# A change to a kernel

A Trainium2 kernel in Tile. Each change is traced through the code before it is run; then its result is given, and at the end why.

## The inputs

From the reference program:

~~~python
D_MODEL = 1024
BATCH = 1
SEQ = 2048
DEPTH = 1
DEC_BATCH = 8
DEC_SEQ = 8
PAST_LEN = 4096
PAGE_SIZE = 128
MIX_W = D_MODEL
ATT_W = MIX_W // 2
MLSTM_W = MIX_W - ATT_W
HEAD_DIM = 64
N_HEADS = ATT_W // HEAD_DIM
N_KV_HEADS = 2
GQA_GROUP = N_HEADS // N_KV_HEADS
KV_W = N_KV_HEADS * HEAD_DIM
WINDOW = 128
BLOCK = WINDOW
M_HEADS = 4
M_HEAD_DIM = MLSTM_W // M_HEADS
CONV_W = 4
N_META = 16
META_PAD = BLOCK - N_META
D_FF = -(-8 * D_MODEL // (3 * 256)) * 256
IN_SPLITS = (ATT_W, KV_W, KV_W, MLSTM_W, MLSTM_W, MLSTM_W, M_HEADS, M_HEADS)
IN_W = sum(IN_SPLITS)
ALIBI_SLOPES = tuple(2.0 ** (-8.0 * (h + 1) / N_HEADS) for h in range(N_HEADS))
DEEPNORM_ALPHA = (2.0 * DEPTH) ** 0.25
DEEPNORM_BETA = (8.0 * DEPTH) ** -0.25
EPS = 1e-5
kernel_name = 'hymba_swa_sink_mlstm_deepnorm_step'
_first_inputs = setup_inputs
_narrow_inputs = setup_inputs
~~~

The reference program's inputs, by name, type and shape:

~~~text
x_prompt: float32 [1, 2048, 1024]
x_sample: float32 [8, 8, 1024]
cache_k: float32 [1, 8, 128, 2, 64]
cache_v: float32 [1, 8, 128, 2, 64]
state_conv: float32 [1, 8, 3, 512]
state_C: float32 [1, 8, 4, 128, 128]
state_n: float32 [1, 8, 4, 128]
state_m: float32 [1, 8, 4]
meta_tokens: float32 [16, 1024]
w_in: float32 [1, 1024, 2312]
w_conv: float32 [1, 4, 512]
b_conv: float32 [1, 512]
w_mq: float32 [1, 4, 128, 128]
w_mk: float32 [1, 4, 128, 128]
b_i: float32 [1, 4]
b_f: float32 [1, 4]
attn_sinks: float32 [1, 8]
g_attn: float32 [1, 512]
g_mlstm: float32 [1, 512]
w_out: float32 [1, 1024, 1024]
ln1_g: float32 [1, 1024]
ln1_b: float32 [1, 1024]
w_gate: float32 [1, 1024, 2816]
w_up: float32 [1, 1024, 2816]
w_down: float32 [1, 2816, 1024]
ln2_g: float32 [1, 1024]
ln2_b: float32 [1, 1024]
~~~

## The kernel

This version passes the check below. Parts that the changes do not touch are left out, as marked.

~~~python
from contextlib import ExitStack
import numpy as np
import concourse.bass as bass
import concourse.tile as tile
from concourse import mybir
from concourse._compat import with_exitstack
F32 = mybir.dt.float32
F32R = mybir.dt.float32r
I32 = mybir.dt.int32
AF = mybir.ActivationFunctionType
ALU = mybir.AluOpType
AX = mybir.AxisListType
D = 1024
KD = 8
SEQ = 2048
NM = 16
NS = 64
P0 = NM
S0 = NM + SEQ
T = S0 + NS
NCH = SEQ // 128
NFF = 22
NY = SEQ + NS
EPS = 1e-5
ALPHA = 2.0 ** 0.25
BIG = 1e30
TMW = 128 + 4 * 129 + 512
C_T, C_U, C_BD, C_ID, C_QS, C_US, C_MS, C_SEL, C_SS = 0, 256, 384, 512, 640, 644, 708, 772, 780
C_END = 782
Q_WC, Q_BC, Q_GA, Q_GM, Q_L1G, Q_L1B, Q_L2G, Q_L2B, Q_SS = 0, 16, 20, 24, 28, 36, 44, 52, 60
Q_END = 62
IN_GROUPS = [426, 426, 426, 426, 424]
FF_GROUPS = [424, 424, 424, 424, 416]
SLICES = [5, 5, 6, 6]
@with_exitstack
def tile_hymba(
    ctx: ExitStack,
    tc: tile.TileContext,
    xT, w1a, w1b, wo, wg, wu, wd, wmap, par, rows, ckT, cv, sC, smT, sconv, cst, tabs,
    yT, pk, pv, pconv, pS, pm, skT, sv, osconv, oS, osm,
):
    nc = tc.nc
    V, A, G, PE, SP = nc.vector, nc.scalar, nc.gpsimd, nc.tensor, nc.sync
    dram = ctx.enter_context(tc.tile_pool(name="dram", bufs=1, space=bass.MemoryType.DRAM))
    FM = dram.tile([128, 13, T], F32, name="FM")
    TM = dram.tile([NCH, 128, TMW], F32, name="TM")
    TMS = dram.tile([NS + NM, TMW], F32, name="TMS")
    GW = dram.tile([(NCH + 1) * 4, 2, 128], F32, name="GW")
    SGW = dram.tile([4, 136], F32, name="SGW")
    YD = dram.tile([128, KD, NY], F32, name="YD")
    cp = ctx.enter_context(tc.tile_pool(name="const", bufs=1))
    bp = ctx.enter_context(tc.tile_pool(name="bg", bufs=1))
    pg = ctx.enter_context(tc.tile_pool(name="pg", bufs=3, space=bass.MemoryType.PSUM))
    pb = ctx.enter_context(tc.tile_pool(name="pb", bufs=5, space=bass.MemoryType.PSUM))
    def gps(shape=None):
        return pg.tile(shape or [128, 512], F32, tag="g", name="gps")
    def bps(shape=None):
        return pb.tile(shape or [128, 512], F32, tag="b", name="bps")
    C = cp.tile([128, C_END], F32, name="C")
    Q = cp.tile([128, Q_END], F32, name="Q")
    R = cp.tile([128, 16], F32, name="R")
    one1 = cp.tile([1, 128], F32, name="one1")
    A.dma_start(out=C, in_=cst)
    A.dma_start(out=Q, in_=par)
    A.dma_start(out=R, in_=rows.to_broadcast([128, 16]))
    ident = C[:, C_ID:C_ID + 128]
    U = C[:, C_U:C_U + 128]
    sinks = R[:, 8:16]
    avg = cp.tile([128, 128], F32, name="avg")
    V.memset(avg, 1.0 / D)
    V.memset(one1, 1.0)
    NC4 = (NCH + 1) * 4
    At = cp.tile([128, NC4 + 4], F32, name="At")
    WK = cp.tile([128, NC4 + 4], F32, name="WK")
    ENM = cp.tile([128, NC4 + 4], F32, name="ENM")
    DEC = cp.tile([128, NC4], F32, name="DEC")
    Gt = cp.tile([128, NCH + 2, 8], F32, name="Gt")
    def hi_of(eng, out, src):
        if eng == "a":
            A.copy(out, src)
        elif eng == "p":
            G.tensor_scalar(out=out, in0=src, scalar1=1.0, scalar2=0.0, op0=ALU.mult, op1=ALU.add)
        else:
            V.tensor_copy(out, src)
    def split(eng, hi, lo, src):
        hi_of(eng, hi, src)
        V.tensor_tensor(out=lo, in0=src, in1=hi.bitcast(F32), op=ALU.subtract)
    def mm3(out, wh, wl, xh, xl, start, stop):
        PE.matmul(out, lhsT=wh, rhs=xh, start=start, stop=False)
        PE.matmul(out, lhsT=wh, rhs=xl, start=False, stop=False)
        PE.matmul(out, lhsT=wl, rhs=xh, start=False, stop=stop)
    def rsqrt(v, y, t):
        V.tensor_scalar(out=t.bitcast(I32), in0=v.bitcast(I32), scalar1=1, scalar2=None,
                        op0=ALU.logical_shift_right)
        V.tensor_scalar(out=y.bitcast(I32), in0=t.bitcast(I32), scalar1=-1.0,
                        scalar2=float(0x5F3759DF), op0=ALU.mult, op1=ALU.add)
        for _ in range(3):
            V.tensor_tensor(out=t, in0=v, in1=y, op=ALU.mult)
            V.scalar_tensor_tensor(out=t, in0=t, scalar=-0.5, in1=y, op0=ALU.mult, op1=ALU.mult)
            V.scalar_tensor_tensor(out=y, in0=t, scalar=1.5, in1=y, op0=ALU.add, op1=ALU.mult)
    flip = [0]
    with ExitStack() as s1:
        wp = s1.enter_context(tc.tile_pool(name="w1a", bufs=1, reuse_waits="tile"))
        xp = s1.enter_context(tc.tile_pool(name="x1a", bufs=2, reuse_waits="tile"))
        tp = s1.enter_context(tc.tile_pool(name="t1a", bufs=3, reuse_waits="tile"))
        def load_x(cols):
            raw = xp.tile([128, KD, 128], F32, tag="x", name="xr", bufs=8)
            hi = xp.tile([128, KD, 128], F32R, tag="x", name="xh", bufs=8)
            lo = xp.tile([128, KD, 128], F32R, tag="x", name="xl", bufs=8)
            n = 0
            for c0, w in cols:
                SP.dma_start(out=raw[:, :, n:n + w], in_=xT[:, :, c0:c0 + w])
                n += w
            split("a", hi[:, :, 0:n], lo[:, :, 0:n], raw[:, :, 0:n])
            return hi, lo, n
        tiles = [[(P0 + 128 * c, 128)] for c in range(NCH)] + [[(S0, NS), (0, NM)]]
        xs = {0: load_x(tiles[0])}
        wh, wl = [], []
        for k in range(KD):
            raw = wp.tile([128, 1160], F32, tag="w1r", name="w1r", bufs=3)
            hi = wp.tile([128, 1160], F32R, name=f"w1h{k}")
            lo = wp.tile([128, 1160], F32R, name=f"w1l{k}")
            SP.dma_start(out=raw, in_=w1a[:, k, :])
            split("a" if k % 2 else "p", hi, lo, raw)
            wh.append(hi)
            wl.append(lo)
        CUT = [(0, 392), (392, 384), (776, 384)]
        for i in range(NCH + 1):
            if i + 1 <= NCH:
                xs[i + 1] = load_x(tiles[i + 1])
            xh, xl, n = xs.pop(i)
            ps = []
            for c0, w in CUT:
                p = (gps if flip[0] % 8 < 3 else bps)()
                flip[0] += 1
                for k in range(KD):
                    mm3(p[0:n, 0:w], xh[:, k, 0:n], xl[:, k, 0:n], wh[k][:, c0:c0 + w],
                        wl[k][:, c0:c0 + w], k == 0, k == KD - 1)
                ps.append(p)
            pa, pbk, pc = ps
            st = tp.tile([128, TMW], F32, tag="st", name="st")
            vm = st[:, 128:128 + 516].rearrange("p (h e) -> p h e", e=129)
            sm = tp.tile([128, 2], F32, tag="sm", name="sm")
            V.tensor_reduce(out=sm[0:n], in_=pa[0:n, 0:128].rearrange("p (g d) -> p g d", g=2),
# ... lines 145 to 149 left out
            if i >= NCH - 1:
                vo = tp.tile([128, 128], F32, tag="vo", name="vo")
                A.copy(vo[0:n], pa[0:n, 0:128])
                if i == NCH - 1:
                    A.dma_start(out=pv, in_=vo)
                else:
                    A.dma_start(out=sv[120:128].rearrange("i s c -> s i c"), in_=vo[0:NS])
            if i < NCH:
                V.tensor_copy(Gt[:, 1 + i, :], pa[:, 128:136])
            else:
                V.memset(Gt[:, 0, :], 0.0)
                V.memset(Gt[:, NCH + 1, :], 0.0)
                V.tensor_copy(Gt[0:NS, NCH + 1, :], pa[0:NS, 128:136])
                V.tensor_copy(Gt[0:NM, 0, :], pa[NS:NS + NM, 128:136])
            G.memset(vm[:, :, 128:129], 1.0)
            A.copy(vm[0:n, 0:2, 0:128], pa[0:n, 136:392].rearrange("p (h e) -> p h e", h=2))
            V.tensor_copy(vm[0:n, 2:4, 0:128], pbk[0:n, 0:256].rearrange("p (h e) -> p h e", h=2))
            o = st[:, 644:1156]
            A.activation(out=o[0:n, 0:128], in_=pbk[0:n, 256:384], func=AF.Tanh, scale=0.5)
            A.activation(out=o[0:n, 128:512], in_=pc[0:n, 0:384], func=AF.Tanh, scale=0.5)
            G.tensor_scalar(out=o[0:n], in0=o[0:n], scalar1=0.5, scalar2=0.5, op0=ALU.mult, op1=ALU.add)
            if i < NCH:
                A.dma_start(out=TM[i], in_=st)
            else:
                A.dma_start(out=TMS, in_=st[0:n])
    def gates():
        N4 = NC4 + 4
        big = bp.tile([128, 8, 256], F32, tag="P", name="gsc")
        scr = big.rearrange("p a b -> p (a b)")
        used = [0]
        def tmp(w, p=128):
            o = used[0]
            used[0] += w
            assert used[0] <= 2048
            return scr[0:p, o:o + w]
        c3 = "p (c h) -> p c h"
        NCC = NCH + 2
        li, f, nf, e, u, d, ru, lf = (tmp(N4) for _ in range(8))
        def v3(x):
            return x.rearrange(c3, h=4)
        def bro(o):
            return R[:, o:o + 4].unsqueeze(1).to_broadcast([128, NCC, 4])
        V.tensor_tensor(out=v3(li), in0=Gt[:, :, 0:4], in1=bro(0), op=ALU.add)
        V.tensor_tensor(out=v3(f), in0=Gt[:, :, 4:8], in1=bro(4), op=ALU.add)
        V.scalar_tensor_tensor(out=nf, in0=f, scalar=-1.0, in1=f, op0=ALU.mult, op1=ALU.min)
        A.activation(out=e, in_=nf, func=AF.Exp)
        V.tensor_scalar(out=u, in0=e, scalar1=1.0, scalar2=None, op0=ALU.add)
# ... lines 197 to 200 left out
        V.tensor_tensor(out=d, in0=d, in1=u, op=ALU.add)
        V.scalar_tensor_tensor(out=lf, in0=f, scalar=0.0, in1=d, op0=ALU.min, op1=ALU.subtract)
        sl = slice(NC4, N4)
        Us = C[0:NS, C_US:C_US + NS]
# ... lines 205 to 223 left out
        V.tensor_copy(aTsb, aT[0:NC4, 0:128])
        V.tensor_tensor_scan(cm, aTsb, aTsb, -3e38, ALU.max, ALU.max)
        ab = tmp(2, NC4)
        V.tensor_copy(ab[:, 0:1], cm[:, 127:128])
        V.tensor_copy(ab[0:4, 0:1], cm[0:4, NM - 1:NM])
        V.tensor_copy(ab[:, 1:2], bT[0:NC4, 127:128])
        V.tensor_copy(ab[0:4, 1:2], bT[0:4, NM - 1:NM])
        idc = C[0:NC4, C_ID:C_ID + NC4]
        ra = bps()
# ... lines 233 to 241 left out
        for h in range(4):
            def st4(x):
                return x.rearrange("p (c h) -> p h c", h=4)[:, h, :]
            V.tensor_tensor_scan(st4(mend), st4(am), st4(bl), 0.0, ALU.max, ALU.add)
        V.memset(mg[:, 0:4], 0.0)
        V.tensor_copy(mg[:, 4:NC4], mend[:, 0:NC4 - 4])
        V.tensor_tensor(out=mg[:, NC4:2 * NC4], in0=mg[:, 0:NC4], in1=am, op=ALU.max)
        A.dma_start(out=pm, in_=mend[:, NC4 - 4:NC4])
        mc = bps()
# ... lines 251 to 253 left out
        gw = tmp(256, NC4)
        V.tensor_scalar(out=gw[:, 0:128], in0=cm, scalar1=mcs, scalar2=None, op0=ALU.max)
        A.activation(out=gw[:, 128:256], in_=gw[:, 0:128], func=AF.Exp, scale=-1.0, bias=mcs)
        A.dma_start(out=GW.rearrange("r g t -> r (g t)"), in_=gw)
# ... lines 258 to 270 left out
        for i in range(1, 8):
            V.tensor_tensor(out=cm3[:, :, i:i + 1], in0=cm3[:, :, i:i + 1], in1=cm3[:, :, i - 1:i], op=ALU.max)
        sm8 = tmp(8, 4)
        A.dma_start(out=sm8, in_=smT)
        sg = tmp(136, 4)
        mb8 = sm8.unsqueeze(2).to_broadcast([4, 8, 8])
        g3 = sg[:, 0:64].rearrange(s8, i=8)
        V.tensor_tensor(out=g3, in0=cm3, in1=mb8, op=ALU.max)
        w3 = sg[:, 64:128].rearrange(s8, i=8)
        V.tensor_tensor(out=w3, in0=mb8, in1=g3, op=ALU.subtract)
# ... lines 281 to 301 left out
    def t2k(tag, shape, bufs, dt=F32):
        return bp.tile(shape, dt, tag=tag, name=tag, bufs=bufs)
# ... lines 304 to 321 left out
    def att_rstd(o, w):
        sq = t2k("sq", [128, 512], 1)
        A.activation(out=sq[:, 0:w], in_=o[:, 0:w], func=AF.Square)
        yield
        return (yield from spread_rstd(sq, 128, w // 128, C[:, C_BD:C_BD + 128:64], 2, bps))
    def bg_attn(c):
        nk = NM + 128 if c == 0 else 256
        k0 = 0 if c == 0 else P0 + 128 * (c - 1)
        q0 = P0 + 128 * c
        npv = NM if c == 0 else 128
        qt = t2k("qt", [128, 4, 128], 2)
        kt = t2k("kt", [128, 256], 2)
        vt = t2k("vt", [128, 2, 128], 2)
        SP.dma_start(out=qt, in_=FM[:, 0:4, q0:q0 + 128])
        SP.dma_start(out=kt[:, 0:nk], in_=FM[:, 4, k0:k0 + nk])
        if c == 0:
            SP.dma_start(out=vt[0:NM, 0, :], in_=TMS[NS:NS + NM, 0:128])
        else:
            SP.dma_start(out=vt[:, 0, :], in_=TM[c - 1, :, 0:128])
        SP.dma_start(out=vt[:, 1, :], in_=TM[c, :, 0:128])
# ... lines 342 to 345 left out
        for tt in range(2):
# ... lines 347 to 351 left out
            for j in range(2):
                for g in range(2):
                    h = 4 * g + 2 * tt + j
                    V.tensor_tensor_reduce(Pt[:, h, 0:nk], s[g][:, j, 0:nk],
                                           C[:, C_T + 256 - nk:C_T + 256], 2.0 ** -(h + 1),
                                           sinks[:, h:h + 1], ALU.add, ALU.max,
                                           accum_out=mxs[:, h:h + 1])
            yield
# ... lines 360 to 372 left out
        halves = [(0, npv, 0), (nk - 128, 128, 1)]
        for c0, n, j in halves:
            ps = []
            for g in range(2):
                pt = bps()
                for t in range(4):
                    PE.transpose(pt[0:n, 128 * t:128 * t + 128], Pt[:, 4 * g + t, c0:c0 + n], ident)
                p = t2k("pt", [128, 512], 3)
                A.copy(p[0:n], pt[0:n])
                ps.append(p)
            yield
            for g in range(2):
# ... lines 385 to 394 left out
        SP.dma_start(out=YD[:, 0:4, 128 * c:128 * c + 128], in_=ys)
        yield
    state = {}
    def mlstm_tail(nd, n, enm, o, y0):
        dn = t2k("dn", [128, 64], 2)
        for j in range(2):
            V.tensor_copy(dn[0:n, 2 * j:2 * j + 2].unsqueeze(2), nd[j][0:n, :, 128:129])
        d4, r4 = dn[0:n, 0:4], dn[0:n, 4:8]
        V.scalar_tensor_tensor(out=r4, in0=d4, scalar=-1.0, in1=d4, op0=ALU.mult, op1=ALU.max)
        V.tensor_tensor(out=r4, in0=r4, in1=enm, op=ALU.max)
        V.reciprocal(out=r4, in_=r4)
        hh = t2k("hh", [128, 4, 128], 1)
        bs = dn[0:n, 32:56].rearrange("p (h s) -> p h s", h=4)
        mv = dn[0:n, 8:16].rearrange("p (h s) -> p h s", h=4)
        for h in range(4):
            V.scalar_tensor_tensor(out=hh[0:n, h, :], in0=nd[h // 2][0:n, h % 2, 0:128],
                                   scalar=dn[0:n, 4 + h:5 + h], in1=o[0:n, 128 * h:128 * h + 128],
                                   op0=ALU.mult, op1=ALU.mult)
        for h in range(4):
            V.bn_stats(out=bs[:, h, :], in_=hh[0:n, h, :])
        for h in range(4):
            V.bn_aggr(out=mv[:, h, :], in_=bs[:, h, :])
        ve, ry, tt = dn[0:n, 16:20], dn[0:n, 20:24], dn[0:n, 24:28]
        V.tensor_scalar(out=ve.unsqueeze(2), in0=mv[:, :, 1:2], scalar1=EPS, scalar2=None, op0=ALU.add)
        rsqrt(ve, ry, tt)
        for h in range(4):
            V.tensor_scalar(out=hh[0:n, h, :], in0=hh[0:n, h, :], scalar1=mv[:, h, 0:1],
                            scalar2=ry[:, h:h + 1], op0=ALU.subtract, op1=ALU.mult)
        yield
        tp = bps()
        for h in range(4):
            PE.transpose(tp[:, 128 * h:128 * h + n], hh[0:n, h, :], C[0:n, C_ID:C_ID + n])
        ys = t2k("ys", [128, 4, 128], 2)
        V.tensor_tensor(out=ys[:, :, 0:n], in0=tp.rearrange("p (h t) -> p h t", h=4)[:, :, 0:n],
                        in1=Q[:, Q_GM:Q_GM + 4].unsqueeze(2).to_broadcast([128, 4, n]), op=ALU.mult)
        SP.dma_start(out=YD[:, 4:8, y0:y0 + n], in_=ys[:, :, 0:n])
        yield
    def bg_meta():
        km = t2k("fm", [128, 4, 128], 2)
        vm = t2k("vmo", [128, 4, 129], 1)
        SP.dma_start(out=km[:, :, 0:NM], in_=FM[:, 9:13, 0:NM])
        SP.dma_start(out=vm[0:NM].rearrange("p h e -> p (h e)"), in_=TMS[NS:NS + NM, 128:644])
        wkv = t2k("wkv", [128, 4, 129], 1)
        G.tensor_tensor(out=wkv[0:NM], in0=vm[0:NM],
                        in1=WK[0:NM, 0:4].unsqueeze(2).to_broadcast([NM, 4, 129]), op=ALU.mult)
        kp = bps()
        for h in range(4):
            PE.transpose(kp[0:NM, 128 * h:128 * h + 128], km[:, h, 0:NM], ident)
        kk = t2k("ktm", [128, 4, 128], 1)
        A.copy(kk[0:NM].rearrange("p h k -> p (h k)"), kp[0:NM])
        S = t2k("S", [128, 4, 129], 2)
        for j in range(2):
            u = bps()
            for hh in range(2):
                h = 2 * j + hh
                PE.matmul(u[:, 129 * hh:129 * hh + 129], lhsT=kk[0:NM, h, :], rhs=wkv[0:NM, h, :],
                          start=True, stop=True)
            A.copy(S[:, 2 * j:2 * j + 2, :], u[:, 0:258].rearrange("p (h e) -> p h e", h=2))
        state["S"] = S
        yield
    def bg_ml(c):
        t0 = P0 + 128 * c
        r0 = 4 * (c + 1)
        qm = t2k("fm", [128, 4, 128], 2)
# ... lines 459 to 461 left out
        SP.dma_start(out=km, in_=FM[:, 9:13, t0:t0 + 128])
        SP.dma_start(out=qm, in_=FM[:, 5:9, t0:t0 + 128])
        SP.dma_start(out=gw.rearrange("p h g t -> p (h g t)"),
                     in_=GW[r0:r0 + 4].rearrange("r g t -> (r g t)").unsqueeze(0).to_broadcast([128, 1024]))
        SP.dma_start(out=vmo, in_=TM[c, :, 128:TMW])
# ... lines 467 to 491 left out
        S = state["S"]
        Sn = t2k("S", [128, 4, 129], 2)
        nd = []
        for j in range(2):
# ... lines 496 to 506 left out
            for hh in range(2):
                h = 2 * j + hh
                PE.matmul(x[:, hh, 0:129], lhsT=qs[:, h, :], rhs=S[:, h, :], start=True, stop=False)
                PE.matmul(x[:, hh, 0:129], lhsT=gm[:, h, :], rhs=vm[:, h, :], start=False, stop=True)
            nd.append(x[:, :, 0:129])
            yield
        state["S"] = Sn
        if c == NCH - 1:
            SP.dma_start(out=pS, in_=Sn)
        yield from mlstm_tail(nd, 128, ENM[:, r0:r0 + 4], o, 128 * c)
    def bg_sample_attn():
# ... lines 518 to 520 left out
        SP.dma_start(out=qt, in_=FM[:, 0:4, S0:T])
        SP.dma_start(out=kt, in_=FM[:, 4, S0:T])
        SP.dma_start(out=vt[0:NS], in_=TMS[0:NS, 0:128])
# ... lines 524 to 528 left out
        for hf in range(2):
# ... lines 530 to 539 left out
            for g in range(2):
                pr = slice(64 * g, 64 * g + 64)
                tb = t2k("pt", [128, 192], 3)
                SP.dma_start(out=tb, in_=tabs[:, 2 * g + hf, :])
                s = bps()
                sn = bps()
                lq = qr2[pr, 128 * hf:128 * hf + 128]
                PE.matmul(s, lhsT=lq, rhs=ckt[pr].rearrange("p n s -> p (n s)"), start=True, stop=True)
                PE.matmul(sn[:, 0:NS], lhsT=lq, rhs=kt[pr, :], start=True, stop=True)
                X = t2k("P", [128, 192], 1)
                qsc = C[:, C_SS + g:C_SS + g + 1]
# ... lines 551 to 558 left out
                snk = Q[:, Q_SS + g:Q_SS + g + 1]
                V.tensor_reduce(out=m[:, 0:1], in_=X, axis=AX.X, op=ALU.max)
                V.tensor_tensor(out=m[:, 0:1], in0=m[:, 0:1], in1=snk, op=ALU.max)
                V.tensor_scalar(out=m[:, 1:2], in0=m[:, 0:1], scalar1=-1.0, scalar2=None, op0=ALU.mult)
                A.activation(out=X, in_=X, func=AF.Exp, bias=m[:, 1:2], accum_out=m[:, 2:3])
# ... lines 564 to 573 left out
                yield
                oc = o[pr, 128 * hf:128 * hf + 128]
                PE.matmul(oc, lhsT=vt[0:NS, pr], rhs=ps[0:NS, 128:256], start=True, stop=False,
                          skip_group_check=True)
                for n in range(4):
# ... lines 579 to 590 left out
        SP.dma_start(out=YD[:, 0:4, SEQ:NY], in_=ys[:, :, 0:NS])
        yield
    def bg_sample_ml():
        qm = t2k("fm", [128, 4, NS], 2)
        km = t2k("fm", [128, 4, NS], 2)
        sg = t2k("gw", [128, 4, 136], 1)
        vmo = t2k("vmo", [128, 1028], 1)
        SP.dma_start(out=km, in_=FM[:, 9:13, S0:T])
        SP.dma_start(out=qm, in_=FM[:, 5:9, S0:T])
        SP.dma_start(out=sg.rearrange("p h t -> p (h t)"),
                     in_=SGW.rearrange("h t -> (h t)").unsqueeze(0).to_broadcast([128, 544]))
        SP.dma_start(out=vmo[0:NS], in_=TMS[0:NS, 128:TMW])
# ... lines 603 to 642 left out
            G.tensor_tensor(out=we[0:NS], in0=wkv[0:NS, h, :].unsqueeze(1).to_broadcast([NS, 8, 129]),
                            in1=C[0:NS, C_SEL:C_SEL + 8].unsqueeze(2).to_broadcast([NS, 8, 129]), op=ALU.mult)
            for n0, n1 in ((0, 3), (3, 6), (6, 8)):
                w = (n1 - n0) * 129
                u = bps()
                PE.matmul(u[:, 0:w], lhsT=kk[0:NS, h, :], rhs=we[0:NS, n0:n1, :].rearrange("p n e -> p (n e)"),
                          start=True, stop=True)
                for n in range(n0, n1):
                    V.scalar_tensor_tensor(out=S[:, n, :], in0=S[:, n, :],
                                           scalar=sg[:, h, 128 + n:129 + n],
                                           in1=u[:, 129 * (n - n0):129 * (n - n0) + 129],
                                           op0=ALU.mult, op1=ALU.add)
            SP.dma_start(out=oS[:, :, h, :], in_=S)
            yield
        yield from mlstm_tail([x[:, :, 0:129] for x in nd], NS, ENM[0:NS, ks], o, SEQ)
    queue = [(NM, 1, bg_meta())]
    for c in range(NCH):
        queue.append((P0 + 128 * (c + 1), 10, bg_attn(c)))
        queue.append((P0 + 128 * (c + 1), 8, bg_ml(c)))
    queue.append((T, 14, bg_sample_attn()))
    queue.append((T, 12, bg_sample_ml()))
    done = [0]
    ready = [0]
    def bg_step():
        while done[0] < len(queue) and queue[done[0]][0] <= ready[0]:
            try:
                next(queue[done[0]][2])
                return True
            except StopIteration:
                done[0] += 1
        return False
    def bg_drain(col):
        while done[0] < len(queue) and queue[done[0]][0] <= col:
            if not bg_step():
                break
    def steps_to(col):
        n = 0
        for i in range(done[0], len(queue)):
            n += queue[i][1]
            if queue[i][0] >= col:
                break
        return n
    credit = [0.0]
    def pace(rate):
        credit[0] += rate
        while credit[0] >= 1.0:
            credit[0] -= 1.0
            if not bg_step():
                credit[0] = 0.0
                break
    with ExitStack() as s1:
        wp = s1.enter_context(tc.tile_pool(name="w1b", bufs=1, reuse_waits="tile"))
        xp = s1.enter_context(tc.tile_pool(name="x1b", bufs=1, reuse_waits="tile"))
        tp = s1.enter_context(tc.tile_pool(name="t1b", bufs=1, reuse_waits="tile"))
        MT = [5, 6, 7, 8, 0, 1, 2, 3, 4]
        wh, wl = {}, {}
        def load_w(m):
            raw = wp.tile([128, KD, 128], F32, tag="wbr", name="wbr", bufs=2)
            hi = wp.tile([128, KD, 128], F32R, name=f"wbh{m}")
            lo = wp.tile([128, KD, 128], F32R, name=f"wbl{m}")
            SP.dma_start(out=raw, in_=w1b[:, m, :].rearrange("p (k j) -> p k j", j=128))
            split("p" if m % 2 else "a", hi, lo, raw)
            wh[m], wl[m] = hi, lo
        xg = {}
        def load_xg(g, k):
            c0 = sum(IN_GROUPS[:g])
            w = IN_GROUPS[g]
            raw = xp.tile([128, 426], F32, tag="x", name="xr", bufs=20)
            hi = xp.tile([128, 426], F32R, tag="x", name="xh", bufs=20)
            lo = xp.tile([128, 426], F32R, tag="x", name="xl", bufs=20)
            SP.dma_start(out=raw[:, 0:w], in_=xT[:, k, c0:c0 + w])
            split("a", hi[:, 0:w], lo[:, 0:w], raw[:, 0:w])
            xg[g, k] = (hi, lo)
        for k in range(KD):
            load_xg(0, k)
            if k < 2:
                load_w(MT[k])
        mapr = wp.tile([128, 8, 128], F32, name="mapr")
        ext = {}
        for g, w in enumerate(IN_GROUPS):
            c0 = sum(IN_GROUPS[:g])
            wp_ = w if g < 4 else w - NS
            def conv(h):
                e, es = ext[g, h]
                z = tp.tile([128, 426], F32, tag="cz", name="cz", bufs=2)
                th = tp.tile([128, 426], F32, tag="ct", name="ct", bufs=1)
                runs = [(z[:, 0:wp_], lambda j: e[:, j:j + wp_])]
                if es is not None:
                    runs.append((z[:, wp_:w].rearrange("p (n i) -> p n i", i=8), lambda j: es[:, :, j:j + 8]))
                for o, src in runs:
                    V.tensor_scalar(out=o, in0=src(0), scalar1=Q[:, Q_WC + 4 * h:Q_WC + 4 * h + 1],
                                    scalar2=Q[:, Q_BC + h:Q_BC + h + 1], op0=ALU.mult, op1=ALU.add)
                    for j in range(1, 4):
                        V.scalar_tensor_tensor(out=o, in0=src(j), scalar=Q[:, Q_WC + 4 * h + j:Q_WC + 4 * h + j + 1],
                                               in1=o, op0=ALU.mult, op1=ALU.add)
                A.activation(out=th[:, 0:w], in_=z[:, 0:w], func=AF.Tanh, scale=0.5)
                V.scalar_tensor_tensor(out=z[:, 0:w], in0=th[:, 0:w], scalar=1.0, in1=z[:, 0:w],
                                       op0=ALU.add, op1=ALU.mult)
                return z
            def maps(h, cc):
                for j in range(2):
                    p = gps()
                    m = 4 * j + h
                    PE.matmul(p[:, 0:w], lhsT=mapr[:, m, :], rhs=cc[:, 0:w], start=True, stop=True)
                    ev = tp.tile([128, 426], F32, tag="ev", name="ev", bufs=4)
                    A.activation(out=ev[:, 0:w], in_=p[:, 0:w], func=AF.Copy,
                                 scale=0.5 if j == 0 else 0.5 * 128.0 ** -0.5)
                    A.dma_start(out=FM[:, 5 + 4 * j + h, c0:c0 + w], in_=ev[:, 0:w])
            conved = {}
            for idx, m in enumerate(MT):
                if g == 0 and idx + 2 < len(MT):
                    load_w(MT[idx + 2])
                if g == 0 and idx == 3:
                    SP.dma_start(out=mapr, in_=wmap)
                if g == 0 and idx == 2:
                    gates()
                p = gps()
                for k in range(KD):
                    xh, xl = xg[g, k]
                    mm3(p[:, 0:w], wh[m][:, k, :], wl[m][:, k, :], xh[:, 0:w], xl[:, 0:w], k == 0, k == KD - 1)
                if m < 4:
                    ev = tp.tile([128, 426], F32, tag="ev", name="ev", bufs=4)
                    A.activation(out=ev[:, 0:w], in_=p[:, 0:w], func=AF.Copy, scale=C[:, C_QS + m:C_QS + m + 1])
                    A.dma_start(out=FM[:, m, c0:c0 + w], in_=ev[:, 0:w])
                elif m == 4:
                    ev = tp.tile([128, 426], F32, tag="ev", name="ev", bufs=4)
                    A.copy(ev[:, 0:w], p[:, 0:w])
                    A.dma_start(out=FM[:, 4, c0:c0 + w], in_=ev[:, 0:w])
                    if g == 4:
                        A.dma_start(out=pk, in_=ev[:, S0 - 128 - c0:S0 - c0])
                        A.dma_start(out=skT[:, :, 120:128],
                                    in_=ev[:, S0 - c0:T - c0].rearrange("p (n i) -> p n i", i=8))
                else:
                    h = m - 5
                    e = tp.tile([128, 429], F32, tag="ext", name="ext", bufs=5)
                    if g == 0:
                        V.memset(e[:, 0:3], 0.0)
                    else:
                        pw = IN_GROUPS[g - 1]
                        V.tensor_copy(e[:, 0:3], ext[g - 1, h][0][:, pw:pw + 3])
                    A.copy(e[:, 3:3 + wp_], p[:, 0:wp_])
                    es = None
                    if g == 4:
                        es = tp.tile([128, 8, 11], F32, tag="exs", name="exs", bufs=4)
                        A.dma_start(out=es[:, :, 0:3], in_=sconv[:, h])
                        A.copy(es[:, :, 3:11], p[:, wp_:w].rearrange("p (n i) -> p n i", i=8))
                        A.dma_start(out=pconv[:, h, :], in_=e[:, wp_:wp_ + 3])
                        A.dma_start(out=osconv[:, h], in_=es[:, :, 8:11])
                    ext[g, h] = (e, es)
                    conved[h] = conv(h)
                if idx >= 4 and idx < 8:
                    maps(idx - 4, conved.pop(idx - 4))
                left = (4 - g) * 9 + 8 - idx
                want = steps_to(min(P0 + 512, ready[0]))
                if g > 1:
                    pace(steps_to(P0 + 512) / (left + 1.0))
            if g + 1 < 5:
                for k in range(KD):
                    load_xg(g + 1, k)
            ready[0] = c0 + w
    SP.dma_start(out=skT[:, :, 0:120], in_=ckT[:, :, 8:128])
    SP.dma_start(out=sv[0:120], in_=cv[8:128])
    with ExitStack() as s2:
        fp = s2.enter_context(tc.tile_pool(name="ffn", bufs=1, reuse_waits="tile"))
        def wtile(src, n, eng):
            raw = fp.tile([128, 8, 128], F32, tag="w", name="wr", bufs=8)
            hi = fp.tile([128, 8, 128], F32R, tag="w", name="wh", bufs=8)
            lo = fp.tile([128, 8, 128], F32R, tag="w", name="wl", bufs=8)
            SP.dma_start(out=raw[:, 0:n], in_=src.rearrange("p (k j) -> p k j", j=128))
            split("a", hi[:, 0:n], lo[:, 0:n], raw[:, 0:n])
            return hi, lo
        wc = [0]
        def weng():
            wc[0] += 1
            return "p" if wc[0] % 3 == 0 else "a"
        def ftmp():
            return fp.tile([128, 424], F32, tag="ft", name="ft", bufs=5)
        def xpair():
            return tuple(fp.tile([128, 424], F32R, tag="xy", name=n, bufs=23) for n in ("xyh", "xyl"))
        def load_y(g):
            c0, w = sum(FF_GROUPS[:g]), FF_GROUPS[g]
            out = []
            for k in range(KD):
                raw = fp.tile([128, 424], F32, tag="xy", name="yr", bufs=23)
                SP.dma_start(out=raw[:, 0:w], in_=YD[:, k, c0:c0 + w])
                h, l = xpair()
                split("a", h[:, 0:w], l[:, 0:w], raw[:, 0:w])
                out.append((h, l))
            return out
        def load_z(g):
            c0, w = sum(FF_GROUPS[:g]), FF_GROUPS[g]
            out = []
            for k in range(KD):
                z = fp.tile([128, 424], F32, tag="z", name="z", bufs=16)
                SP.dma_start(out=z[:, 0:w], in_=xT[:, k, P0 + c0:P0 + c0 + w])
                out.append(z)
            return out
        def add_to(s, z, m, w):
            if m == 1:
                G.tensor_tensor(out=s[:, 0:w], in0=z[0][:, 0:w], in1=z[1][:, 0:w], op=ALU.add)
            elif m > 1:
                G.tensor_tensor(out=s[:, 0:w], in0=s[:, 0:w], in1=z[m][:, 0:w], op=ALU.add)
        def out_proj(z, y, w):
            s = fp.tile([128, 424], F32, tag="zs", name="zs", bufs=2)
            for m in range(KD):
                h, l = wtile(wo[:, m, :], 8, weng())
                p = gps()
                for k in range(KD):
                    mm3(p[:, 0:w], h[:, k, :], l[:, k, :], y[k][0][:, 0:w], y[k][1][:, 0:w], k == 0, k == KD - 1)
                V.scalar_tensor_tensor(out=z[m][:, 0:w], in0=z[m][:, 0:w], scalar=ALPHA, in1=p[:, 0:w],
                                       op0=ALU.mult, op1=ALU.add)
                add_to(s, z, m, w)
            return s
        def norm(z, w, s):
            mu = gps()
            PE.matmul(mu[:, 0:w], lhsT=avg, rhs=s[:, 0:w], start=True, stop=True)
            q = ftmp()
            for k in range(KD):
                V.tensor_tensor(out=z[k][:, 0:w], in0=z[k][:, 0:w], in1=mu[:, 0:w], op=ALU.subtract)
                if k == 0:
                    A.activation(out=q[:, 0:w], in_=z[k][:, 0:w], func=AF.Square)
                else:
                    t = ftmp()
                    A.activation(out=t[:, 0:w], in_=z[k][:, 0:w], func=AF.Square)
# ... lines 867 to 869 left out
        def ln1(z, w, s, out):
            ry = yield from norm(z, w, s)
            for k in range(KD):
                zk = z[k][:, 0:w]
                V.tensor_tensor(out=zk, in0=zk, in1=ry[:, 0:w], op=ALU.mult)
                A.activation(out=zk, in_=zk, func=AF.Identity, scale=Q[:, Q_L1G + k:Q_L1G + k + 1],
                             bias=Q[:, Q_L1B + k:Q_L1B + k + 1])
                h, l = xpair()
                split("p", h[:, 0:w], l[:, 0:w], zk)
                out.append((h, l))
            yield
        def ln2(z, g, s):
            c0, w = sum(FF_GROUPS[:g]), FF_GROUPS[g]
            ry = yield from norm(z, w, s)
            for k in range(KD):
                zk = z[k][:, 0:w]
                V.tensor_tensor(out=zk, in0=zk, in1=ry[:, 0:w], op=ALU.mult)
                A.activation(out=zk, in_=zk, func=AF.Identity, scale=Q[:, Q_L2G + k:Q_L2G + k + 1],
                             bias=Q[:, Q_L2B + k:Q_L2B + k + 1])
                A.dma_start(out=yT[:, k, c0:c0 + w], in_=zk)
            yield
        def gate_up(j, x, w):
            ps = []
            for src in (wg, wu):
                h, l = wtile(src[:, j, :], 8, weng())
                p = gps()
                for k in range(KD):
                    mm3(p[:, 0:w], h[:, k, :], l[:, k, :], x[k][0][:, 0:w], x[k][1][:, 0:w], k == 0, k == KD - 1)
                ps.append(p)
            pgt, pu = ps
            t = ftmp()
            hr = fp.tile([128, 424], F32, tag="h", name="hr", bufs=19)
            hh = fp.tile([128, 424], F32R, tag="h", name="hh", bufs=19)
            hl = fp.tile([128, 424], F32R, tag="h", name="hl", bufs=19)
# ... lines 904 to 906 left out
            V.scalar_tensor_tensor(out=hr[:, 0:w], in0=t[:, 0:w], scalar=0.5, in1=pu[:, 0:w],
                                   op0=ALU.mult, op1=ALU.mult)
            split("a", hh[:, 0:w], hl[:, 0:w], hr[:, 0:w])
            return hh, hl
        def down(z, h, s, w, zs):
            j0 = sum(SLICES[:s])
            n = SLICES[s]
            for m in range(KD):
                wh_, wl_ = wtile(wd[:, m, 128 * j0:128 * (j0 + n)], n, weng())
                p = gps()
                for k in range(n):
                    mm3(p[:, 0:w], wh_[:, k, :], wl_[:, k, :], h[k][0][:, 0:w], h[k][1][:, 0:w], k == 0, k == n - 1)
                zm = z[m][:, 0:w]
                V.scalar_tensor_tensor(out=zm, in0=zm, scalar=ALPHA if s == 0 else 1.0, in1=p[:, 0:w],
                                       op0=ALU.mult, op1=ALU.add)
                if zs is not None:
                    add_to(zs, z, m, w)
                yield
        NG = len(FF_GROUPS)
        ends = [P0 + sum(FF_GROUPS[:g + 1]) for g in range(NG)]
        ready[0] = T
        def need(g):
            e = ends[g]
            if e > S0:
                return T
            return P0 + -(-(e - P0) // 128) * 128
        bg_drain(need(0))
        z = load_z(0)
# ... lines 935 to 937 left out
        for n in (8, 4, 0):
            next(ln)
            for _ in range(n):
                bg_step()
        pend = None
        for g in range(NG):
            w = FF_GROUPS[g]
            last = g == NG - 1
            rate = 0.0 if last else steps_to(need(g + 1)) / 60.0
            j = 0
            for s, n in enumerate(SLICES):
                hs = []
                for i in range(n):
                    hs.append(gate_up(j, x1, w))
                    j += 1
                    if pend is not None and j in (2, 3):
                        next(pend)
                    pace(2 * rate)
                ln = None
                if s == len(SLICES) - 1 and not last:
                    bg_drain(need(g + 1))
                    zn = load_z(g + 1)
                    yn = load_y(g + 1)
                    xn = []
                    ln = ln1(zn, FF_GROUPS[g + 1], out_proj(zn, yn, FF_GROUPS[g + 1]), xn)
                    next(ln)
                zs = None
                if s == len(SLICES) - 1:
                    zs = fp.tile([128, 424], F32, tag="zs", name="zs", bufs=2)
                for m, _ in enumerate(down(z, hs, s, w, zs)):
                    if ln is not None and m in (3, 4):
                        next(ln)
                    pace(rate)
            pend = ln2(z, g, zs)
            next(pend)
            if not last:
                z, x1 = zn, xn
# ... lines 975 to 1005 left out
def _layout(x):
    f = {n: np.asarray(a) for n, a in x.items()}
    cat = np.concatenate
    X = cat([f["meta_tokens"], f["x_prompt"][0], f["x_sample"].reshape(NS, D)], 0)
    def feat(w):
        return w.reshape(-1, 128, w.shape[1]).transpose(1, 0, 2)
    def mtile(w):
        k, m = w.shape
        return w.reshape(k // 128, 128, m // 128, 128).transpose(1, 2, 0, 3).reshape(128, m // 128, k)
    w = f["w_in"][0]
    q, k, v, c, vm, o, gi, gf = np.split(w, np.cumsum([512, 128, 128, 512, 512, 512, 4]), 1)
    perm = cat([np.arange(64) + 64 * h for t in range(4) for h in (t, 4 + t)])
    out = {}
    out["xT"] = feat(X.T)
    out["w1a"] = feat(cat([v, gi, gf, vm, o], 1))
    out["w1b"] = mtile(cat([q[:, perm], k, c], 1))
    wo = f["w_out"][0]
    out["wo"] = mtile(cat([wo[perm], wo[512:]], 0))
    out["wg"], out["wu"], out["wd"] = (mtile(f[n][0]) for n in ("w_gate", "w_up", "w_down"))
    out["wmap"] = cat([f["w_mq"][0], f["w_mk"][0]], 0).transpose(1, 0, 2)
    def col(a):
        return a.reshape(-1, 128).T
    sk = f["attn_sinks"][0]
    pr = np.arange(128)
# ... lines 1030 to 1041 left out
_INS = ["xT", "w1a", "w1b", "wo", "wg", "wu", "wd", "wmap", "par", "rows", "ckT", "cv", "sC", "smT", "sconv",
        "cst", "tabs"]
_OUTS = [("yT", (128, KD, NY)), ("pk", (128, 128)), ("pv", (128, 128)), ("pconv", (128, 4, 3)),
         ("pS", (128, 4, 129)), ("pm", (1, 4)), ("skT", (128, 8, 128)), ("sv", (128, 8, 128)),
         ("osconv", (128, 4, 8, 3)), ("oS", (128, 8, 4, 129)), ("osm", (4, 8))]
def kernel(**inputs):
# ... lines 1048 to 1052 left out
    for name in _INS:
        a = lay[name]
        arrays[f"in_{name}"] = a
        args.append(nc.dram_tensor(f"in_{name}", a.shape, mybir.dt.from_np(a.dtype), kind="ExternalInput").ap())
    for name, shape in _OUTS:
        args.append(nc.dram_tensor(f"out_{name}", shape, F32, kind="ExternalOutput").ap())
# ... lines 1059 to 1082 left out
~~~

## The check

Each version is built for the chip and then run in the instruction-level simulator with its race detector on. The run must end, and the outputs must be finite and agree with the reference within bounds. A version can fail by a data race, a semaphore race, a deadlock, NaN or inf, wrong values, a read of memory that it has not written, or a refusal by the build. The simulator fills memory that was never written with NaN and refuses most reads of bytes that still belong to an earlier tile. Tile gives a tile its slot at its first write; tiles of one tag take their slots in the order in which the code first writes them, while other ready work may be reordered; a deadlock over slots is found when the kernel is built.

## Change 1, to the kernel above

~~~diff
--- before.py
+++ after.py
@@ -49,7 +49,9 @@
     SGW = dram.tile([4, 136], F32, name="SGW")
     YD = dram.tile([128, KD, NY], F32, name="YD")
     cp = ctx.enter_context(tc.tile_pool(name="const", bufs=1))
-    bp = ctx.enter_context(tc.tile_pool(name="bg", bufs=1))
+    early = ExitStack()
+    ep = early.enter_context(tc.tile_pool(name="early", bufs=1, side="right", reuse_waits="tile"))
+    bp = None
     pg = ctx.enter_context(tc.tile_pool(name="pg", bufs=3, space=bass.MemoryType.PSUM))
     pb = ctx.enter_context(tc.tile_pool(name="pb", bufs=5, space=bass.MemoryType.PSUM))
     def gps(shape=None):
@@ -99,14 +101,38 @@
             V.scalar_tensor_tensor(out=t, in0=t, scalar=-0.5, in1=y, op0=ALU.mult, op1=ALU.mult)
             V.scalar_tensor_tensor(out=y, in0=t, scalar=1.5, in1=y, op0=ALU.add, op1=ALU.mult)
     flip = [0]
+    MT = [5, 6, 7, 8, 0, 1, 2, 3, 4]
+    NEARLY = 4
+    wbh, wbl, xg, b1 = {}, {}, {}, {}
+    s1b = ExitStack()
+    wep = s1b.enter_context(tc.tile_pool(name="w1b0", bufs=1, reuse_waits="tile"))
+    def load_w(i):
+        m = MT[i]
+        pl, pr = (wep, ep) if i < NEARLY else (b1["w"], b1["w"])
+        raw = pr.tile([128, KD, 128], F32, tag="wbr", name="wbr", bufs=1 if i < NEARLY else 2)
+        hi = pl.tile([128, KD, 128], F32R, name=f"wbh{m}")
+        lo = pl.tile([128, KD, 128], F32R, name=f"wbl{m}")
+        SP.dma_start(out=raw, in_=w1b[:, m, :].rearrange("p (k j) -> p k j", j=128))
+        split("p" if i % 2 else "a", hi, lo, raw)
+        wbh[m], wbl[m] = hi, lo
+    def load_xg(g, k):
+        c0 = sum(IN_GROUPS[:g])
+        w = IN_GROUPS[g]
+        pl, nb = (ep, 18) if g == 0 else (b1["x"], 20)
+        raw = pl.tile([128, 426], F32, tag="x", name="xr", bufs=nb)
+        hi = pl.tile([128, 426], F32R, tag="x", name="xh", bufs=nb)
+        lo = pl.tile([128, 426], F32R, tag="x", name="xl", bufs=nb)
+        SP.dma_start(out=raw[:, 0:w], in_=xT[:, k, c0:c0 + w])
+        split("a", hi[:, 0:w], lo[:, 0:w], raw[:, 0:w])
+        xg[g, k] = (hi, lo)
     with ExitStack() as s1:
         wp = s1.enter_context(tc.tile_pool(name="w1a", bufs=1, reuse_waits="tile"))
         xp = s1.enter_context(tc.tile_pool(name="x1a", bufs=2, reuse_waits="tile"))
-        tp = s1.enter_context(tc.tile_pool(name="t1a", bufs=3, reuse_waits="tile"))
+        tp = s1.enter_context(tc.tile_pool(name="t1a", bufs=2, reuse_waits="tile"))
         def load_x(cols):
-            raw = xp.tile([128, KD, 128], F32, tag="x", name="xr", bufs=8)
-            hi = xp.tile([128, KD, 128], F32R, tag="x", name="xh", bufs=8)
-            lo = xp.tile([128, KD, 128], F32R, tag="x", name="xl", bufs=8)
+            raw = xp.tile([128, KD, 128], F32, tag="x", name="xr", bufs=6)
+            hi = xp.tile([128, KD, 128], F32R, tag="x", name="xh", bufs=6)
+            lo = xp.tile([128, KD, 128], F32R, tag="x", name="xl", bufs=6)
             n = 0
             for c0, w in cols:
                 SP.dma_start(out=raw[:, :, n:n + w], in_=xT[:, :, c0:c0 + w])
@@ -117,7 +143,7 @@
         xs = {0: load_x(tiles[0])}
         wh, wl = [], []
         for k in range(KD):
-            raw = wp.tile([128, 1160], F32, tag="w1r", name="w1r", bufs=3)
+            raw = ep.tile([128, 1160], F32, tag="w1r", name="w1r", bufs=3)
             hi = wp.tile([128, 1160], F32R, name=f"w1h{k}")
             lo = wp.tile([128, 1160], F32R, name=f"w1l{k}")
             SP.dma_start(out=raw, in_=w1a[:, k, :])
@@ -126,6 +152,11 @@
             wl.append(lo)
         CUT = [(0, 392), (392, 384), (776, 384)]
         for i in range(NCH + 1):
+            if i == NCH - 4:
+                for j in range(NEARLY):
+                    load_w(j)
+                for k in range(KD):
+                    load_xg(0, k)
             if i + 1 <= NCH:
                 xs[i + 1] = load_x(tiles[i + 1])
             xh, xl, n = xs.pop(i)
@@ -174,7 +205,7 @@
                 A.dma_start(out=TMS, in_=st[0:n])
     def gates():
         N4 = NC4 + 4
-        big = bp.tile([128, 8, 256], F32, tag="P", name="gsc")
+        big = ep.tile([128, 8, 256], F32, name="gsc")
         scr = big.rearrange("p a b -> p (a b)")
         used = [0]
         def tmp(w, p=128):
@@ -657,10 +688,13 @@
         yield from mlstm_tail([x[:, :, 0:129] for x in nd], NS, ENM[0:NS, ks], o, SEQ)
     queue = [(NM, 1, bg_meta())]
     for c in range(NCH):
-        queue.append((P0 + 128 * (c + 1), 10, bg_attn(c)))
-        queue.append((P0 + 128 * (c + 1), 8, bg_ml(c)))
-    queue.append((T, 14, bg_sample_attn()))
-    queue.append((T, 12, bg_sample_ml()))
+        e = P0 + 128 * (c + 1)
+        queue.append((e, 12, bg_attn(c)))
+        queue.append((e, 8, bg_ml(c)))
+        if c == 5:
+            queue.append((e, 16, bg_sample_attn()))
+        if c == 8:
+            queue.append((e, 12, bg_sample_ml()))
     done = [0]
     ready = [0]
     def bg_step():
@@ -690,33 +724,11 @@
             if not bg_step():
                 credit[0] = 0.0
                 break
-    with ExitStack() as s1:
+    with s1b as s1:
         wp = s1.enter_context(tc.tile_pool(name="w1b", bufs=1, reuse_waits="tile"))
         xp = s1.enter_context(tc.tile_pool(name="x1b", bufs=1, reuse_waits="tile"))
+        b1.update(w=wp, x=xp)
         tp = s1.enter_context(tc.tile_pool(name="t1b", bufs=1, reuse_waits="tile"))
-        MT = [5, 6, 7, 8, 0, 1, 2, 3, 4]
-        wh, wl = {}, {}
-        def load_w(m):
-            raw = wp.tile([128, KD, 128], F32, tag="wbr", name="wbr", bufs=2)
-            hi = wp.tile([128, KD, 128], F32R, name=f"wbh{m}")
-            lo = wp.tile([128, KD, 128], F32R, name=f"wbl{m}")
-            SP.dma_start(out=raw, in_=w1b[:, m, :].rearrange("p (k j) -> p k j", j=128))
-            split("p" if m % 2 else "a", hi, lo, raw)
-            wh[m], wl[m] = hi, lo
-        xg = {}
-        def load_xg(g, k):
-            c0 = sum(IN_GROUPS[:g])
-            w = IN_GROUPS[g]
-            raw = xp.tile([128, 426], F32, tag="x", name="xr", bufs=20)
-            hi = xp.tile([128, 426], F32R, tag="x", name="xh", bufs=20)
-            lo = xp.tile([128, 426], F32R, tag="x", name="xl", bufs=20)
-            SP.dma_start(out=raw[:, 0:w], in_=xT[:, k, c0:c0 + w])
-            split("a", hi[:, 0:w], lo[:, 0:w], raw[:, 0:w])
-            xg[g, k] = (hi, lo)
-        for k in range(KD):
-            load_xg(0, k)
-            if k < 2:
-                load_w(MT[k])
         mapr = wp.tile([128, 8, 128], F32, name="mapr")
         ext = {}
         for g, w in enumerate(IN_GROUPS):
@@ -750,8 +762,8 @@
                     A.dma_start(out=FM[:, 5 + 4 * j + h, c0:c0 + w], in_=ev[:, 0:w])
             conved = {}
             for idx, m in enumerate(MT):
-                if g == 0 and idx + 2 < len(MT):
-                    load_w(MT[idx + 2])
+                if g == 0 and NEARLY <= idx + 3 < len(MT):
+                    load_w(idx + 3)
                 if g == 0 and idx == 3:
                     SP.dma_start(out=mapr, in_=wmap)
                 if g == 0 and idx == 2:
@@ -759,7 +771,7 @@
                 p = gps()
                 for k in range(KD):
                     xh, xl = xg[g, k]
-                    mm3(p[:, 0:w], wh[m][:, k, :], wl[m][:, k, :], xh[:, 0:w], xl[:, 0:w], k == 0, k == KD - 1)
+                    mm3(p[:, 0:w], wbh[m][:, k, :], wbl[m][:, k, :], xh[:, 0:w], xl[:, 0:w], k == 0, k == KD - 1)
                 if m < 4:
                     ev = tp.tile([128, 426], F32, tag="ev", name="ev", bufs=4)
                     A.activation(out=ev[:, 0:w], in_=p[:, 0:w], func=AF.Copy, scale=C[:, C_QS + m:C_QS + m + 1])
@@ -792,14 +804,16 @@
                     conved[h] = conv(h)
                 if idx >= 4 and idx < 8:
                     maps(idx - 4, conved.pop(idx - 4))
-                left = (4 - g) * 9 + 8 - idx
-                want = steps_to(min(P0 + 512, ready[0]))
-                if g > 1:
-                    pace(steps_to(P0 + 512) / (left + 1.0))
+                left = (4 - g) * 9 + 4 - idx
+                if g > 0:
+                    pace(steps_to(P0 + 512) / max(left, 1.0))
             if g + 1 < 5:
                 for k in range(KD):
                     load_xg(g + 1, k)
             ready[0] = c0 + w
+            if g == 0:
+                early.close()
+                bp = ctx.enter_context(tc.tile_pool(name="bg", bufs=1, side="right", reuse_waits="tile"))
     SP.dma_start(out=skT[:, :, 0:120], in_=ckT[:, :, 8:128])
     SP.dma_start(out=sv[0:120], in_=cv[8:128])
     with ExitStack() as s2:
~~~

### Trace

1. The hunks in order.
- Pools: `ep` (side="right", reuse_waits="tile") opens early, and `bp` becomes None.
- `load_w` and `load_xg` move up. Early weights go to `wep`. Raw weights (tag "wbr", 1 buffer) and group 0's x (tag "x", 18 buffers) go to `ep`.
- Phase 1a: `t1a` drops from 3 to 2 buffers, tag "x" from 8 to 6, and `w1r` moves to `ep`.
- At `i == NCH - 4` the first four weights and all of group 0's x are loaded.
- `gates` takes `gsc` from `ep`.
- Queue: `bg_sample_attn` now follows c == 5 and `bg_sample_ml` follows c == 8, with column `e` instead of T. The attention estimate goes from 10 to 12.
- Phase 1b: `with s1b as s1`, loads through `b1`, and `load_w(idx + 3)`.
- Pacing: `left = (4 - g) * 9 + 4 - idx`, called for g > 0, divided by `max(left, 1.0)`.
- After group 0, `early.close()` runs and `bp` opens on the right.

2. Is `bp` used while None? `t2k` reads it only inside background generators and the feed-forward norms. Those run from `pace`, guarded by `if g > 0`, or later. `bp` is assigned at the end of g == 0. The printed part of `gates` uses `ep` at g = 0, idx = 2, before `early.close()`; its left-out lines are not guessed at.

3. Pool nesting. On the left are const, `w1b0`, then w1a/x1a/t1a, which close before w1b/x1b/t1b open; `s1b` closes the rest together. On the right is `ep`, then `bp`. Both sides are last-in, first-out. `s1b` already holds `w1b0` when `with s1b` enters it, which an ExitStack allows.

4. Space in phase 1a, bytes per partition. const is about 6.2 K. The tiles of `ep` take 3*4640 + 4096 + 18*1704 + 8192 = 56,880 before padding. `wep` is 8*4096 = 32,768. w1h/w1l is 16*4640 = 74,240. x is 24,576. st is 2*4624, plus about 1 K. The sum is near 204,900, against about 208 KiB (212,992) usable by the Trainium skill's SBUF page, so the margin is above 5 KiB. Phase 1b with `ep` is near 205,070. Phase 1b with `bp` instead holds the same non-`bp` bytes as before, 148,188 on both sides.

5. Slots. Tag "x" of `ep`: at k = 0 raw, hi and lo take 3. At k = 7, fourteen hi/lo are live and three more make 17 of 18. Phase 1a's x: two hi/lo pairs plus one raw make 5 of 6. "wbr" with one buffer: the next raw waits for the copy and subtract of the last, and neither depends on a later load. No cycle appears.

6. Weights. `NEARLY <= idx + 3 < 9` gives idx 1 to 5, loading entries 4 to 8. Entry 4 is loaded at idx 1 and used at idx 4; entry 8 is loaded at idx 5 and used at idx 8. Entries 0 to 3 come from phase 1a. The matmul reads `wbh` and `wbl`, the names that `load_w` fills.

7. Queue order: who writes the sample columns before the moved read? `bg_sample_attn` loads `FM[:, 0:4, S0:T]` and `FM[:, 4, S0:T]`, columns 2064 to 2127. IN_GROUPS puts these in g = 4 (c0 = 1704, w = 424). Rows 0 to 3 are written at idx 4 to 7 and row 4 at idx 8, since `MT[8] = 4`. The old column T kept the generator shut until `ready[0] = T`. The new column is 16 + 768 = 784. After g = 1, `ready[0]` is 852, so the gate is already open during g = 2. Only pacing holds the read back.

8. Does pacing hold it to idx 8 of g = 4? The exact yields of `bg_attn` and `bg_ml` lie partly in left-out lines, so the queue's own estimates (1, 12, 8) stand in. Cumulative ends: meta 1, attn0 13, ml0 21, ml1 41, ml2 61, attn3 73, ml3 81, attn4 93, ml4 101, attn5 113, ml5 121.
First trips, g = 1: `steps_to(528)` = 73 and left = 31 give 2.35, so 2 steps are done; the next rate, 72/30, brings 4; after nine trips, 22. A middle trip at g = 2, left = 18, reaches 35. The end of g = 2 is 45 and the end of g = 3 is 68.

9. g = 4, where `steps_to` never returns 0 because it always counts the current entry even past column 528.
- idx 0: 12/4, total 71.
- idx 1: 12/3, total 75.
- idx 2: 8/2, total 79.
- idx 3: 8/1, total 87.
- idx 4: 12, total 99.
- idx 5: 8, total 107.
- idx 6: 12, total 119.
- idx 7: 8, total 127.

The total passes 121 at idx 7, so `bg_sample_attn` starts there. Its loads precede its first printed yield. Row 4 of FM is written only in the next trip, idx 8.

10. How sensitive is this to the unseen yields? Fewer real yields than estimated reach the sample entry sooner. About 13 per attention still gives roughly 131 against 127. At about 14 the start would slip to idx 8, after the write, and be safe. Printed yields are two in the tt loop, two in the halves, one in `att_rstd` and one at the end, so a count near 10 to 12 is plausible but not shown.

11. What would Tile do with the early read? The read is traced before the write of `FM[:, 4, S0:T]`, so it gets no dependency on that write; the later write waits for the read instead. That is ordered, hence no race. The DMA brings never-written DRAM, NaN, into `kt`. The matmul into `sn` then carries it into the scores, the exponential and `YD[:, 0:4, SEQ:NY]`, then yT.

12. `bg_sample_ml` (column 1168) stands behind `bg_sample_attn`, c = 6 to 8 of both kinds, so phase 1b is over before it: `SGW` and FM rows 5 to 12 are written by then. `bg_drain(need(g))` still works, since columns are nondecreasing and the last need is T. YD's sample columns are drained before the last feed-forward group loads them.

13. Weighing: memory, slots and weight order close. The open place is the gate of `bg_sample_attn`, column 784 with data that appears at column 2128. With the queue's estimates the read comes one trip early and picks up unwritten DRAM. The forecast is NaN in the sample attention; the remaining doubt is the unseen yield counts.

Verdict before the run: it produces NaN or inf (chance of passing: 27 in 100).

### Result

The version produced NaN or inf.

~~~text
NonfiniteError: FM_57 has 8192 nan elements, 100%
~~~

## Trying a fix

Steps 7 to 11 found it: 8192 is 128 partitions times 64 columns, the `kt` load of `FM[:, 4, S0:T]`, all unwritten. The repair holds both moved sample entries until `ready[0]` is T, while keeping column `e` for draining; using T there would stop `bg_drain(need(1))` early if such an entry were still in front.

~~~diff
--- before.py
+++ after.py
@@ -688,4 +688,5 @@
         yield from mlstm_tail([x[:, :, 0:129] for x in nd], NS, ENM[0:NS, ks], o, SEQ)
     queue = [(NM, 1, bg_meta())]
+    late = set()
     for c in range(NCH):
         e = P0 + 128 * (c + 1)
@@ -693,11 +694,15 @@
         queue.append((e, 8, bg_ml(c)))
         if c == 5:
+            late.add(len(queue))
             queue.append((e, 16, bg_sample_attn()))
         if c == 8:
+            late.add(len(queue))
             queue.append((e, 12, bg_sample_ml()))
     done = [0]
     ready = [0]
+    def gate(i):
+        return T if i in late else queue[i][0]
     def bg_step():
-        while done[0] < len(queue) and queue[done[0]][0] <= ready[0]:
+        while done[0] < len(queue) and gate(done[0]) <= ready[0]:
             try:
                 next(queue[done[0]][2])
~~~

`ready[0]` reaches T only after idx 8 of g = 4, so every sample read is traced after its FM write and waits for it. Queue order, pools and tile sizes stay; every `bg_drain` call printed runs with `ready[0]` at T and so cannot stop short. The sample steps and those behind them move into the feed-forward phase, a changed interleaving. A later fault that the NaN hid is the main remaining risk. Chance of passing: 87 in 100.

The patched version passed the check.

The run confirms the cure in the check: the sample reads now follow their writes. It was not run on a chip. The hold on `bg_sample_ml` was not tested alone; by step 12 it stood behind `bg_sample_attn` anyway. Given up is any background step from the held entry onward in phase 1b. `steps_to` still counts the current entry past its column, which affects pacing and not the gate.

## Why change 1 failed

The rule comes from the code and from Tile's tracing: a read traced before the write gets no dependency on it, so a queue entry's loads may be traced only once every write of what they read has been traced; Tile then makes the loads wait for those writes. Before the change, column T in the queue protected the read; pacing is an estimate and no gate.

A chip would be harmed too: `kt` would hold whatever DRAM held before.

The trace in hindsight. Steps 7 to 9 decided it: the gate column 784 against data at 2128, then the pacing count. Recounted with the queue's estimates the totals hold: 22, 45 and 68 after groups 1 to 3, then 71, 75, 79, 87, 99, 107, 119, 127 against 121, so the start falls at idx 7. One side claim of step 10 is false: recounted the same way with 14 real yields per attention, the total after idx 7 is 134 against 133, so the start still falls at idx 7 and does not slip to idx 8. The forecast did not rest on it.

Steps 8 to 10 rested on the estimates 12 and 8 in place of left-out yields. The message supports the outcome: it fits `kt` failing, so a start before row 4. The onward path to yT in step 11 was not reached; the checker stopped at the FM read. The patched version passed with the gate alone and `steps_to` unchanged.

To carry over. When background work is moved earlier in a queue with a readiness column, compare that column with the last column its loads read, and run the pacing by hand to see whether anything else holds it back.
